# A change to a kernel

A Trainium2 kernel in Tile. Each change is traced through the code before it is run; then its result is given, and at the end why.

## The inputs

From the reference program:

~~~python
D_MODEL = 2048
BATCH = 1
SEQ = 256
DEPTH = 1
DEC_BATCH = 8
DEC_SEQ = 8
PAST_LEN = 2048
PAGE_SIZE = 128
N_META = 16
SSD_HEADS = 32
SSD_HEAD_DIM = 64
SSD_D_INNER = SSD_HEADS * SSD_HEAD_DIM
SSD_GROUPS = 2
SSD_STATE = 128
SSD_CONV = 4
SSD_CONV_DIM = SSD_D_INNER + 2 * SSD_GROUPS * SSD_STATE
ML_HEADS = 8
ML_QK_DIM = 128
ML_V_DIM = 256
ML_D_INNER = ML_HEADS * ML_V_DIM
MIX_WIDTH = SSD_D_INNER + ML_D_INNER
D_FF = 5632
FFN_CONV = 3
CHUNK = 128
EPS = 1e-6
IN_SIZES = [SSD_D_INNER,
            SSD_CONV_DIM,
            SSD_HEADS,
            ML_HEADS * ML_QK_DIM,
            ML_HEADS * ML_QK_DIM,
            ML_D_INNER,
            ML_HEADS,
            ML_HEADS,
            ML_D_INNER]
IN_COLS = int(sum(IN_SIZES))
IN_SPLITS = [int(s) for s in np.cumsum(IN_SIZES)[:-1]]
kernel_name = "hymba_ssd_mlstm_convffn_step"
_first_inputs = setup_inputs
_narrow_inputs = setup_inputs
~~~

The reference program's inputs, by name, type and shape:

~~~text
x_prompt: float32 [1, 256, 2048]
x_sample: float32 [8, 8, 2048]
state_ssd_conv: float32 [1, 8, 3, 2560]
state_ssd: float32 [1, 8, 32, 64, 128]
state_mlstm_C: float32 [1, 8, 8, 128, 256]
state_mlstm_n: float32 [1, 8, 8, 128]
state_mlstm_m: float32 [1, 8, 8]
state_ffn_conv: float32 [1, 8, 2, 11264]
meta_tokens: float32 [16, 2048]
norm1_w: float32 [1, 2048]
w_in: float32 [1, 2048, 10800]
ssd_conv_w: float32 [1, 4, 2560]
ssd_conv_b: float32 [1, 2560]
ssd_dt_bias: float32 [1, 32]
ssd_A_log: float32 [1, 32]
ssd_D: float32 [1, 32]
ssd_norm_w: float32 [1, 2048]
ml_i_bias: float32 [1, 8]
ml_f_bias: float32 [1, 8]
ml_norm_w: float32 [1, 2048]
w_out: float32 [1, 4096, 2048]
norm2_w: float32 [1, 2048]
w_up: float32 [1, 2048, 11264]
ffn_conv_w: float32 [1, 3, 11264]
ffn_conv_b: float32 [1, 11264]
w_down: float32 [1, 5632, 2048]
final_norm_w: float32 [2048]
~~~

## The kernel

This version passes the check below. Parts that the changes do not touch are left out, as marked.

~~~python
from contextlib import ExitStack
import numpy as np
import concourse.bass as bass
import concourse.tile as tile
from concourse import mybir
from concourse._compat import with_exitstack
F32 = mybir.dt.float32
F32R = mybir.dt.float32r
AF = mybir.ActivationFunctionType
ALU = mybir.AluOpType
ADD, SUB, MUL, MAX, MIN = ALU.add, ALU.subtract, ALU.mult, ALU.max, ALU.min
P = 128
WARM = 12
DM = 2048
KB = DM // P
NMETA = 16
TP = 272
NB, TS = 8, 8
T = TP + NB * TS
NP = 256
NQ = 322
ND = 320
DFF = 5632
KF = DFF // P
NU = 16
NH = 8
EPS = 1e-6
KSCALE = 128.0 ** -0.5
CH = [(0, 128), (128, 128), (256, 80)]
_W0 = [0, 41, 42]
_W1 = {t: i for i, t in enumerate(t for t in range(85) if t not in _W0)}
_CST = {}
_off = 0
for _n, _w in [("n1", KB), ("n2", KB), ("fw", KB), ("sn", KB), ("mn", KB), ("dcol", NU),
               ("bias", 1), ("sgn", 1), ("alog", 1), ("m0", NB), ("ind", NB),
               ("ident", P), ("ones", P), ("mask", P), ("mask2", 80),
               ("scw", 20 * 4), ("scb", 20), ("rst", T), ("fcw", 88 * 3), ("fcb", 88)]:
    _CST[_n] = (_off, _w)
    _off += _w
CW = _off
@with_exitstack
def hymba_kernel(ctx, tc, cst, xT, w0, w1, wo, wu, wd, shist, s0, c0n, fhist,
                 yT, conv_o, ssd_o, c_o, m_o, ffn_o):
    nc = tc.nc
    uid = [0]
    def tl(pool, shape, dt=F32, tag=None, **kw):
        uid[0] += 1
        return pool.tile(shape, dt, tag=tag, name=f"{tag}_{uid[0]}", **kw)
    const = ctx.enter_context(tc.tile_pool(name="const", bufs=1))
    wp = ctx.enter_context(tc.tile_pool(name="wp", bufs=3))
    blk = ctx.enter_context(tc.tile_pool(name="blk", bufs=82))
    dram = ctx.enter_context(tc.tile_pool(name="dram", bufs=1, space=bass.MemoryType.DRAM))
    pg = ctx.enter_context(tc.tile_pool(name="pg", bufs=3, space=bass.MemoryType.PSUM))
    def B(dt=F32):
        return tl(blk, [P, T], dt, tag="blk")
    def mm(out, lhsT, rhs, start=True, stop=True):
        nc.tensor.matmul(out, lhsT, rhs, start=start, stop=stop)
    def tt(out, a, b, op):
        nc.vector.tensor_tensor(out, a, b, op=op)
    def gt(out, a, b, op):
        nc.gpsimd.tensor_tensor(out, a, b, op=op)
    def stt(out, a, s, b, op0, op1):
        nc.vector.scalar_tensor_tensor(out, a, s, b, op0=op0, op1=op1)
    def act(out, a, f, **kw):
        nc.scalar.activation(out, a, f, **kw)
    def bank(pool, n, tag="g"):
        return tl(pool, [P, 512], tag=tag)[:, :n]
    ctx.enter_context(tc.manual_schedule(engines={mybir.EngineType.PE, mybir.EngineType.SP}))
    CA = _CST["rst"][0]
    cs = tl(const, [P, CA], tag="cs")
    nc.sync.dma_start(cs[:, 0:KB], cst[:, 0:KB])
    def C(name, i=0, n=None):
        o, w = _CST[name]
        return cs[:, o + i:o + (w if n is None else i + n)]
    x0 = [B() for _ in range(2)]
    for k, x in enumerate(x0):
        nc.scalar.dma_start(x, xT[k])
    eps = tl(const, [P, 1], tag="eps")
# ... lines 79 to 81 left out
    act(tl(const, [P, 1], tag="table"), eps, AF.Copy)
    pw = bank(pg, T)
    for _ in range(WARM):
        mm(pw, warm[:, :P], warm)
    KQV = lambda h: [37 + 6 * h + i for i in range(4)]
    OG = lambda h: [41 + 6 * h, 42 + 6 * h]
# ... lines 88 to 95 left out
    plan = []
    def planned(src, ks):
        ks = list(ks)
        for i in range(0, len(ks), 8):
            k0, k1 = ks[i], ks[min(i + 8, len(ks)) - 1] + 1
            plan.append((src[:, k0 * P:k1 * P], k1 - k0))
    AHEAD = 3
    FIRST = [1, 1] + [2] * 7
# ... lines 104 to 122 left out
        def load(self, i):
            while self.loaded <= min(i, len(plan) - 1):
                src, nk = plan[self.loaded]
                t = tl(wp, [P, 8 * P], tag="raw")
                nc.sync.dma_start(t[:, :nk * P], src)
                self.raw[self.loaded] = t
                self.loaded += 1
# ... lines 130 to 143 left out
        def next(self, nk):
            i = self.used
            self.used += 1
            assert plan[i][1] == nk
            self.split(i + 2)
            self.load(i + 5)
            return self.parts.pop(i)
    feed = Feed()
    gens = []
    def start(gen, half=1):
        gens.append((gen, half))
        next(gen)
    def tick(half=None):
        for g_ in list(gens):
            if None in (half, g_[1]) or half == g_[1]:
                try:
                    next(g_[0])
                except StopIteration:
                    gens.remove(g_)
    def gemm(ps, ks, rhs):
# ... lines 164 to 177 left out
        return ps
    def split(x, scale=None, hi=None, lo=None):
        n = x.shape[1]
        hi, lo = (B(F32R) if t is None else t for t in (hi, lo))
        hi, lo = hi[:, :n], lo[:, :n]
        if scale is None:
            act(hi, x, AF.Copy)
            tt(lo, x, hi.bitcast(F32), SUB)
        else:
            act(hi, x, AF.Identity, scale=scale)
            stt(lo, x, scale, hi.bitcast(F32), MUL, SUB)
        return hi, lo
    class SumSq:
        def __init__(self, n, name):
            self.n, self.name, self.acc = n, name, {}
        def add(self, x, eng=None, q=None):
            eng = eng or nc.gpsimd
            if eng not in self.acc:
                self.acc[eng] = tl(const, [P, T], tag=f"acc{len(self.acc)}")[:, :self.n]
                eng.tensor_tensor(self.acc[eng], x, x, op=MUL)
            else:
                q = (B() if q is None else q)[:, :self.n]
                eng.tensor_tensor(q, x, x, op=MUL)
                eng.tensor_tensor(self.acc[eng], self.acc[eng], q, op=ADD)
        def plus(self, q):
            eng = nc.vector
            if eng not in self.acc:
                self.acc[eng] = q
            else:
                tt(self.acc[eng], self.acc[eng], q, ADD)
        def sqrt(self, pool, r=None, tag="g"):
            ps = bank(pool, self.n, tag)
            accs = list(self.acc.values())
            for i, a_ in enumerate(accs):
                mm(ps, C("ones"), a_, start=i == 0, stop=i == len(accs) - 1)
            r = tl(const, [P, T], tag=self.name)[:, :self.n] if r is None else r
            act(r, ps, AF.Sqrt, scale=1.0 / DM, bias=eps)
            return r
        def rsqrt(self, *args):
            r = self.sqrt(*args)
            nc.vector.reciprocal(r, r)
            return r
# ... lines 220 to 223 left out
    for i, n in enumerate(FIRST):
        for x in [x0[k]] if k < 2 else [B() for _ in range(n)]:
            if k >= 2:
                nc.sync.dma_start(x, xT[k])
            a.append(split(x, C("n1", k, 1)))
            xs_in.append(x)
            k += 1
        feed.split(i)
    feed.split(len(FIRST))
    for k, x in enumerate(xs_in):
        if k % 4 == 0:
            ss.add(x)
        else:
            q = B()
            act(q, x, AF.Square)
            ss.plus(q)
    del xs_in
    nc.sync.dma_start(cs[:, KB:], cst[:, KB:CA])
    order = iter(order)
    def inproj(ti, n=T, pool=pg, tag="g"):
        assert next(order) == ti
        return gemm(bank(pool, n, tag), range(KB), a)
    with ExitStack() as pa:
        ca = pa.enter_context(tc.tile_pool(name="ca", reuse_waits="tile", bufs=1))
        pt = pa.enter_context(tc.tile_pool(name="pt", reuse_waits="tile", bufs=1, space=bass.MemoryType.PSUM))
        pm = pa.enter_context(tc.tile_pool(name="pm", reuse_waits="tile", bufs=2, space=bass.MemoryType.PSUM))
        pieces = [(0, 320, 16), (320, 322, 14), (322, 336, 0)]
        pch = [(0, 16), (16, 128), (144, 128)]
        copy = nc.vector.tensor_copy
        H = 32
        R = tl(const, [P, T], tag="R")
        Rh = tl(const, [P, T], tag="Rh")
        decs = tl(ca, [H, 10], tag="decs")
        decm = tl(ca, [NH, 10], tag="decm")
        mo = tl(ca, [NH, 9], tag="mo")
        dec = tl(ca, [P, 40, 10], tag="dec")
        colA = tl(ca, [P, 3, P], tag="colA")
        colB = tl(ca, [P, 3, 64], tag="colB")
        scr_s = tl(dram, [H, T], tag="scr_s")
        scr_m = tl(dram, [NH, 3, T], tag="scr_m")
        scr_d = tl(dram, [40, 10], tag="scr_d")
        sv = lambda t: t[:, NP:ND].rearrange("p (b t) -> p b t", b=NB)
        gates_done = []
        def gates(ps):
            sv = lambda t: t[:, TP:T].rearrange("p (b t) -> p b t", b=NB)
            def reorder(dst, src, eng):
                for c0, c1, t0 in pieces:
                    eng(dst[:, c0:c1], src[:, t0:t0 + c1 - c0])
            yield
            ss.rsqrt(pm, R, "st")
            nc.vector.tensor_scalar(Rh, R, 0.5, None, op0=MUL)
            u = B()
            for c0, c1, t0 in pieces:
                tt(u[:, t0:t0 + c1 - c0], ps[:, c0:c1], R[:, c0:c1], MUL)
            s = B()
            nc.vector.tensor_scalar(s, u, C("bias"), C("sgn"), op0=ADD, op1=MUL)
            ready.append(1)
            ab = B()
            act(ab, s, AF.Abs)
            e = B()
            act(e, ab, AF.Exp, scale=-1.0)
            rst = B()
            nc.sync.dma_start(rst, cst[:, CA:CA + T])
            ae = tl(ca, [P, 1], tag="ae")
            act(ae[:H], C("alog")[:H], AF.Exp)
            yield
            d2 = B()
# ... lines 291 to 299 left out
            for n in (13, 11, 9):
                stt(q, q, 1.0 / n, s2, ADD, MUL)
            yield
            for n in (7, 5, 3):
                stt(q, q, 1.0 / n, s2, ADD, MUL)
            stt(q, q, 1.0, sr, ADD, MUL)
            r0 = B()
            nc.vector.tensor_scalar(r0, s, 0.0, None, op0=MAX)
            sp = B()
            stt(sp, q, 2.0, r0, MUL, ADD)
            yield
# ... lines 311 to 332 left out
            IF = T2[:NH]
            tt(IF, ig, Fc, SUB)
            la = B()[:NH]
            for c, n in pch:
                nc.vector.tensor_scalar(la[:, c:c + n], IF[:, c:c + n], G1[:, c + n - 1:c + n], None, op0=ADD)
            tt(sv(la), sv(IF), sv(G1)[:, :, 7:8].to_broadcast([NH, NB, TS]), ADD)
            act(la, la, AF.Exp)
            copy(mo[:, 0:1], m[:, TP - 1:TP])
            copy(mo[:, 1:9], sv(m)[:, :, 7])
            nc.scalar.dma_start(m_o, mo)
            yield
            nc.vector.tensor_scalar(T2[32:40], la, KSCALE, None, op0=MUL)
            T2c = B()
            reorder(T2c[:64], T2[:64], copy)
            copy(decm[:, 0:2], wi[:, 143:272:128])
            copy(decm[:, 2:10], sv(wi)[:, :, 7])
            nc.scalar.dma_start(scr_d[H:H + NH], decm)
            for i in range(3):
                rt = B()[:NH]
                reorder(rt, rows[i], nc.gpsimd.tensor_copy)
                nc.scalar.dma_start(scr_m[:, i, :], rt)
            T1 = B()
            dA = B()
            nc.vector.tensor_scalar(dA[:H], sp[:H], ae[:H], -1.0, op0=MUL, op1=MUL)
            nc.vector.tensor_tensor_scan(T1[:H], rst[:H], dA[:H], 0.0, op0=MUL, op1=ADD)
            cum = T1[:H]
            copy(T1[H:2 * H], sp[:H])
            act(decs[:, 0:2], cum[:, 143:272:128], AF.Exp)
            act(decs[:, 2:10], sv(cum)[:, :, 7], AF.Exp)
            nc.scalar.dma_start(scr_d[0:H], decs)
            nc.scalar.dma_start(dec, scr_d.unsqueeze(0).to_broadcast([P, 40, 10]))
            yield
            ta = B()
            for c, n in pch:
                nc.vector.tensor_scalar(ta[:H, c:c + n], cum[:, c:c + n], cum[:, c + n - 1:c + n], -1.0,
                                        op0=SUB, op1=MUL)
            tt(sv(ta[:H]), sv(cum)[:, :, 7:8].to_broadcast([H, NB, TS]), sv(cum), SUB)
            act(T1[2 * H:3 * H], ta[:H], AF.Exp)
            tt(T1[3 * H:], T1[2 * H:3 * H], T1[H:2 * H], MUL)
            T1c = B()
            reorder(T1c, T1, nc.gpsimd.tensor_copy)
            nc.scalar.dma_start(scr_s, T1c[:H])
            yield
            yield
            yield
            pst = tl(pt, [P, 4, P], tag="tr")
            for c, (o, n) in enumerate(CH):
                nc.tensor.transpose(pst[:n, c, :64], T2c[:64, o:o + n], C("ident")[:64, :64])
            for c, (o, n) in enumerate(CH):
                copy(colB[:n, c, :], pst[:n, c, :64])
            yield
            pst = tl(pt, [P, 4, P], tag="tr")
            for c, (o, n) in enumerate(CH):
                nc.tensor.transpose(pst[:n, c, :], T1c[:, o:o + n], C("ident"))
            for c, (o, n) in enumerate(CH):
                copy(colA[:n, c, :], pst[:n, c, :])
            yield
            gates_done.append(1)
        ready = []
        first = [bank(pm, T, "nm"), bank(pg, NQ), bank(pg, NQ)]
        k = 0
        for n in FIRST:
            hi, lo = feed.next(3 * n)
            for i in range(3 * n):
                w, (ah, al), ps = slice(i * P, (i + 1) * P), a[k + i // 3], first[i % 3]
                n_ = ps.shape[1]
                mm(ps, hi[:, w], ah[:, :n_], start=k == 0 and i < 3, stop=False)
                mm(ps, hi[:, w], al[:, :n_], start=False, stop=False)
                mm(ps, lo[:, w], ah[:, :n_], start=False, stop=k + i // 3 == KB - 1)
            k += n
        start(gates(first[0]))
        def transpose3(src, evac):
            pst = tl(pt, [P, 4, P], tag="tr")
            for c, (o, n) in enumerate(CH):
                nc.tensor.transpose(pst[:n, c, :], src[:, o:o + n], C("ident"))
            evac(pst[:, 0:2, :], slice(0, P), slice(0, 2))
            evac(pst[:80, 2:3, :], slice(0, 80), slice(2, 3))
        onesr = tl(ca, [P, P], F32R, tag="onesr")
        nc.vector.tensor_copy(onesr, C("ones"))
        def total(ps, x):
            for i in range(2):
                mm(ps, onesr, x[i], start=i == 0, stop=i == 1)
        def spread(dst, src):
            nc.gpsimd.tensor_copy(dst[:, 0:4, 0:TS], sv(src)[:, 0:4])
            nc.gpsimd.tensor_copy(dst[:, 4:8, TS:2 * TS], sv(src)[:, 4:8])
        def read(cp, states, n):
            pc = bank(pm, n, "st")
            for b in range(NB):
                o = 32 * (b % 4)
                mm(pc[o:o + 32], cp[:, b, :], states[:, b, :n], start=b < 4, stop=b >= 4)
            return pc
        def turned(ys, pst=None):
            n = ys.shape[1] // P
            pst = tl(pt, [P, 4, P], tag="tr") if pst is None else pst
            for i in range(n):
                nc.tensor.transpose(pst[:, i, :], ys[:, i * P:(i + 1) * P], C("ident"))
            v = pst[:, :n, :].rearrange("p i (b u t) -> p i u b t", u=4, t=TS)
            return [v[:, i, :2] for i in range(n)]
        def stacked(d, x, second):
            act(d[0], x, AF.Copy)
            act(d[1 if second else 2], x, AF.Copy)
            tt(d[2 if second else 1], x, d[0].bitcast(F32), SUB)
        def stack(dst, src, n, second):
            for s in range(2):
                stacked([dst[32 * i:32 * i + 32, s, :n] for i in range(3)], src[32 * s:32 * s + 32, 2, :n], second)
        def mstack(dst, src, n, second):
            stacked([dst[32 * i:32 * i + 16, :n] for i in range(3)], src[64:80, 2, :n], second)
        def sb(t):
            return t.rearrange("p (s b t) -> p s b t", s=2, t=TS)
        def masked(dst, src):
            n = src.shape[2]
            gt(dst.rearrange("p (s r) n -> p s r n", s=2), src.bitcast(F32).unsqueeze(2).to_broadcast([96, 2, 4, n]),
               C("ind")[:96].rearrange("p (s r) -> p s r", s=2).unsqueeze(3).to_broadcast([96, 2, 4, n]), MUL)
# ... lines 446 to 450 left out
        nc.vector.tensor_scalar(mask2k, C("mask2"), KSCALE, None, op0=MUL)
        yml = [None] * KB
        og = {}
        WC = [(0, 128, 128), (128, 128, 128), (256, 80, 66)]
        steps = {-1: 99}
        def heads(ml, qps, h, kf, qf, v0, v1):
            while not gates_done or steps.get(h - 1, 0) < 9:
                yield
            for n, _ in enumerate(head(ml, qps, h, kf, qf, v0, v1)):
                steps[h] = n
                yield
        def head(ml, qps, h, kf, qf, v0, v1):
# ... lines 463 to 475 left out
            D = B()
# ... lines 477 to 488 left out
            W = B()
# ... lines 490 to 554 left out
            def update(bs):
                for b in bs:
                    pc = bank(pm, 258, "st")
                    mm(pc, km[:, b, :], vs_[:, b // 4, :])
                    stt(co[:, 1 + b, :], C0[:, b, :], dm[:, 2 + b:3 + b], pc[:, :257], MUL, ADD)
# ... lines 560 to 581 left out
            for i in range(2):
                while (h, i) not in og:
                    yield
                stt(yh[i], og.pop((h, i)), 1.0, yh[i], ADD, MUL)
                yml[2 * h + i] = split(yh[i])
        with tc.tile_pool(name="ml", reuse_waits="tile", bufs=1) as ml:
# ... lines 588 to 590 left out
            for t_ in qps + [kmt.bitcast(F32), vmt.bitcast(F32)]:
                nc.gpsimd.memset(t_, 0.0)
            def kqv(h):
                fe = []
                for i, ti in enumerate(KQV(h)):
                    n = NQ if i == 1 else T
                    ps = inproj(ti, n, *((pm, "nm") if h + i == 0 else ()))
                    f = B()[:, :n]
                    tt(f, ps, R[:, :n], MUL)
                    fe.append(f)
                start(heads(ml, qps, h, *fe), h % 2)
            def oevac(h, i, ps):
                while not ready:
                    yield
                o_ = B()[:, :NQ]
                tt(o_, ps, Rh[:, :NQ], MUL)
                act(o_, o_, AF.Tanh)
                og[h, i] = o_
                yield
            def ogate(h):
                for i, ti in enumerate(OG(h)):
                    start(oevac(h, i, inproj(ti, NQ)))
            for i in range(2):
                start(oevac(0, i, first[1 + i]))
            for x in stream:
                (ogate if x[0] == "o" else kqv)(int(x[1]))
            early = {ti: inproj(ti) for ti in (1,)}
            while gens:
                tick()
        yss = []
        sss = SumSq(NQ, "Rs")
        with tc.tile_pool(name="sd", reuse_waits="tile", bufs=1) as sd:
            bmt = tl(sd, [80, P], tag="bmt")
            nc.gpsimd.memset(bmt, 0.0)
            hist = tl(sd, [P, 20, 24], tag="hist")
            nc.sync.dma_start(hist, shist)
            cso = tl(sd, [P, 20, 27], tag="cso")
            cw = cs[:, _CST["scw"][0]:_CST["scw"][0] + 100]
            nc.vector.tensor_scalar(cw, cw, 0.5, None, op0=MUL)
            def padded(ti):
                pad = tl(sd, [P, 363], tag="pad", bufs=2)
                nc.gpsimd.memset(pad[:, 0:3], 0.0)
                pv = pad[:, 275:363].rearrange("p (b t) -> p b t", b=NB)
                nc.gpsimd.tensor_copy(pv[:, :, 0:3], hist[:, ti, :].rearrange("p (b t) -> p b t", b=NB))
                return pad
            def conv(pad, ps, ti, out, xs=None):
                pv = pad[:, 275:363].rearrange("p (b t) -> p b t", b=NB)
                tt(pad[:, 19:275], ps[:, :NP], R[:, :NP], MUL)
                tt(pv[:, :, 3:11], sv(ps), sv(R), MUL)
                tt(pad[:, 17:19], ps[:, 320:322], R[:, 320:322], MUL)
                tt(pad[:, 3:17], ps[:, 322:336], R[:, 322:336], MUL)
                c = tl(sd, [P, 363], tag="cv", bufs=2)
                act(c[:, :360], pad[:, 0:360], AF.Identity, scale=cw[:, 4 * ti:4 * ti + 1],
                    bias=cw[:, 80 + ti:81 + ti])
                nc.gpsimd.tensor_copy(cso[:, ti, 0:3], pad[:, 272:275])
                nc.gpsimd.tensor_copy(cso[:, ti, 3:27].rearrange("p (b t) -> p b t", b=NB), pv[:, :, 8:11])
                yield
                for j in range(1, 4):
                    stt(c[:, :360], pad[:, j:j + 360], cw[:, 4 * ti + j:4 * ti + j + 1], c[:, :360], MUL, ADD)
                th = tl(sd, [P, 363], tag="th")
                act(th[:, :360], c[:, :360], AF.Tanh)
                yield
                xs = B() if xs is None else xs
                out.append(xs)
                v = lambda t: t[:, 275:363].rearrange("p (b t) -> p b t", b=NB)[:, :, 0:8]
                stt(xs[:, :NP], th[:, 16:272], 1.0, c[:, 16:272], ADD, MUL)
                stt(sv(xs), v(th), 1.0, v(c), ADD, MUL)
                stt(xs[:, 320:322], th[:, 14:16], 1.0, c[:, 14:16], ADD, MUL)
                stt(xs[:, 322:336], th[:, 0:14], 1.0, c[:, 0:14], ADD, MUL)
            def zgate(ps, out):
                zs = B()[:, :NQ]
                tt(zs, ps, Rh[:, :NQ], MUL)
                zt = tl(sd, [P, 363], tag="zt")[:, :NQ]
                act(zt, zs, AF.Tanh)
                yield
                stt(zs, zt, 1.0, zs, ADD, MUL)
                out.append(zs)
            def group(bc, out):
                for _ in range(3):
                    yield
                bf, cf = bc
                pq = tl(pt, [P, 4, P], tag="tr").rearrange("p a b -> p (a b)")
                for c, (o, n, w) in enumerate(WC):
                    mm(pq[:n, o:o + w], bf[:, o:o + n], cf[:, o:o + w])
                cb = tl(sd, [P, T], tag="cb")
                tt(cb[:, :256].rearrange("p (c t) -> p c t", c=2),
                   pq[:, :256].rearrange("p (c t) -> p c t", c=2),
                   C("mask").unsqueeze(1).to_broadcast([P, 2, P]), MUL)
                tt(cb[:80, 256:NQ], pq[:80, 256:NQ], C("mask2")[:80, :66], MUL)
                cp = tl(sd, [P, NB, 32], tag="cp")
                nc.gpsimd.memset(cp, 0.0)
                spread(cp, cf)
                out += [cb, cf, cp]
                yield
                bt = tl(sd, [P, 3, P], tag="bt")
                transpose3(bf, lambda ap, r, c: copy(bt[r, c, :], ap))
                act(bmt[64:80], bt[64:80, 2, :], AF.Copy)
                out.append(bt)
            def unit(j, gc, pad, ps, zz):
                out = []
                cmb = tl(sd, [P, 2, T], tag="cmb", bufs=2)
                nc.sync.dma_start(cmb, scr_s[2 * j:2 * j + 2].unsqueeze(0).to_broadcast([P, 2, T]))
                yield from conv(pad, ps, j, out)
                xs = out[0]
                S0 = tl(sd, [P, NB, P], tag="S0", bufs=2)
                nc.sync.dma_start(S0, s0[j])
                yield
                cb, cf, cp = gc[:3]
                Dm = tl(sd, [P, 2, T], tag="Dm")
                hs = slice(2 * j, 2 * j + 2)
                for hh in range(2):
                    for c, (o, n, w) in enumerate(WC):
                        act(Dm[:n, hh, o:o + w], cmb[:n, hh, o:o + w], AF.Relu, scale=-1.0,
                            bias=colA[:n, c, 2 * j + hh:2 * j + hh + 1])
                act(Dm[:, :, :256], Dm[:, :, :256], AF.Exp, scale=-1.0)
                act(Dm[:80, :, 256:NQ], Dm[:80, :, 256:NQ], AF.Exp, scale=-1.0)
                tt(Dm[:, :, :256], Dm[:, :, :256], cb[:, None, :256].to_broadcast([P, 2, 256]), MUL)
                tt(Dm[:80, :, 256:NQ], Dm[:80, :, 256:NQ],
                   cb[:80, None, 256:NQ].to_broadcast([80, 2, 66]), MUL)
                yield
                bt = gc[3]
                xp = tl(sd, [P, 3, P], tag="xp")
                xw = tl(sd, [P, 3, P], tag="xw")
                def scaled(eng, dst, src, b, r, c):
                    n, k = src.shape[0], src.shape[1]
                    f = lambda t: t.rearrange("p c (h d) -> p c h d", h=2)
                    col = colA[r, c, b + 2 * j:b + 2 * j + 2].unsqueeze(3).to_broadcast([n, k, 2, 64])
                    eng.tensor_tensor(f(dst[r, c, :]), f(src), col, op=MUL)
                def evac(ap, r, c):
                    scaled(nc.vector, xp, ap, 32, r, c)
                    if c.start == 2:
                        scaled(nc.vector, xw, ap, 96, r, c)
                    else:
                        scaled(nc.gpsimd, xw, xp[r, c, :], 64, r, c)
                transpose3(xs, evac)
                xm = tl(sd, [64, 4, P], tag="xm")
                gt(xm, xw[:64, 2:3, :].to_broadcast([64, 4, P]),
                   C("ind")[:64, 0:4].unsqueeze(2).to_broadcast([64, 4, P]), MUL)
                yield
                E = tl(sd, [P, ND], tag="E")
                act(E[0:64], cmb[0:64, 0, :ND], AF.Exp)
                act(E[64:128], cmb[64:128, 1, :ND], AF.Exp)
                yield
                ys = tl(sd, [P, P], tag="ys")
                act(ys, read(cp, S0, P), AF.Copy)
                pi = bank(pm, NQ, "nm")
                for c, (o, n, w) in enumerate(WC):
                    for hh in range(2):
                        mm(pi[64 * hh:64 * hh + 64, o:o + w], xp[:n, c, 64 * hh:64 * hh + 64],
                           Dm[:n, hh, o:o + w])
                pp = bank(pm, 384, "st").rearrange("p (a b) -> p a b", a=3)
                mm(pp[:, 0, :], bmt, xw[:80, 2, :])
                mm(pp[:, 1, :], bt[:, 0, :], xw[:, 0, :])
                mm(pp[:, 2, :], bt[:, 1, :], xw[:, 1, :])
                S1 = tl(sd, [P, P], tag="S1")
                S2 = tl(sd, [P, P], tag="S2")
                so = tl(sd, [P, 9, P], tag="so")
                act(S1, pp[:, 0, :], AF.Copy)
                for hh in range(2):
                    d = slice(64 * hh, 64 * hh + 64)
                    stt(S2[:, d], S1[:, d], dec[:, 2 * j + hh, 0:1], pp[:, 1, d], MUL, ADD)
                for hh in range(2):
                    d = slice(64 * hh, 64 * hh + 64)
                    stt(so[:, 0, d], S2[:, d], dec[:, 2 * j + hh, 1:2], pp[:, 2, d], MUL, ADD)
                y = B()[:, :NQ]
                stt(y, xs[:, :NQ], C("dcol", j, 1), pi, MUL, ADD)
                S04 = S0.rearrange("p b (h d) -> p b h d", h=2)
                gt(S04, S04, dec[:, hs, 2:10].rearrange("p h b -> p b h").unsqueeze(3)
                   .to_broadcast([P, NB, 2, 64]), MUL)
                yield
                yield
                es = sb(E[:, NP:ND])
                pe = bank(pm, 512, "nm")
                tt(es, es, turned(ys, pe[:, 256:384].rearrange("p (a b) -> p a b", a=1))[0], MUL)
                mm(pe[:, 0:128], S1, cf[:, 0:128])
                mm(pe[:, 128:256], S2, cf[:, 128:256])
                tt(E[:, :256], E[:, :256], pe[:, :256], MUL)
                pps = [tl(pm, [P, 512], tag="st").rearrange("p (a b) -> p a b", a=4) for _ in range(2)]
                for i, pp in enumerate(pps):
                    rows = slice(32 * i, 32 * i + 32)
                    mm(pp, bt[rows, 2, :], xm[rows])
                for i, pp in enumerate(pps):
                    tt(so[:, 1 + 4 * i:5 + 4 * i, :], S0[:, 4 * i:4 * i + 4, :], pp, ADD)
                tt(y[:, :ND], y[:, :ND], E, ADD)
                gt(y, y, zz[0], MUL)
                sss.add(y, q=xs)
                yss[j] = y
                yield
                nc.sync.dma_start(ssd_o[j], so)
            yss = [None] * NU
            for g in range(2):
                bc, gc = [], []
                pad = padded(16 + g)
                start(conv(pad, (early.pop(1 + g) if 1 + g in early else inproj(1 + g)), 16 + g, bc))
                pad = padded(18 + g)
                ps = (early.pop(3 + g) if 3 + g in early else inproj(3 + g))
                start(conv(pad, ps, 18 + g, bc, tl(sd, [P, T], tag="cf")))
                start(group(bc, gc))
                for j in range(8 * g, 8 * g + 8):
                    zz = []
                    pad = padded(j)
                    start(unit(j, gc, pad, (early.pop(5 + 2 * j) if 5 + 2 * j in early else inproj(5 + 2 * j)), zz))
                    start(zgate(inproj(6 + 2 * j, NQ), zz))
            def finish():
                nc.sync.dma_start(conv_o, cso)
                for k in range(KB):
                    while yss[k] is None:
                        yield
                    yss[k] = split(yss[k], C("sn", k, 1))
                    if k % 4 == 3:
                        yield
            gens.append((finish(), 1))
            ml_half = lambda o, pool=pg: gemm(bank(pool, NQ), range(16, 32), [None] * 16 + yml)
            p2 = {o: ml_half(o) for o in range(AHEAD)}
            while gens:
                tick()
    blk2 = ctx.enter_context(tc.tile_pool(name="blk2", reuse_waits="tile", bufs=1))
    pbc = ctx.enter_context(ExitStack())
    tmp = pbc.enter_context(tc.tile_pool(name="tmp", reuse_waits="tile", bufs=2))
    pb = ctx.enter_context(tc.tile_pool(name="pb", reuse_waits="tile", bufs=5, space=bass.MemoryType.PSUM))
# ... lines 811 to 814 left out
    for o in range(KB):
        p1 = gemm(bank(pb, NQ), range(16), yss)
        if Rs is None:
            Rs = sss.rsqrt(pb)
        x = tl(tmp, [P, 338], tag="fpad")[:, :NQ]
        nc.sync.dma_start(x, xT[o][:, :NQ])
        if o + AHEAD < KB:
            p2[o + AHEAD] = ml_half(o + AHEAD, pb)
# ... lines 823 to 833 left out
    G = 4
    EAGER = 20
# ... lines 836 to 842 left out
    def up(ti):
        if ti not in ups:
            ups[ti] = gemm(bank(pg if ti % 2 else pb, NQ), range(KB), a2)
# ... lines 846 to 882 left out
    def lazy():
        for k in range(EAGER, KF):
            g_, gs[k] = gs[k], None
            gs[k] = split(g_, hi=tl(blk2, [P, NQ], F32R, tag=old.pop()) if old else None)
            if k % 3 == 1:
                yield
# ... lines 889 to 892 left out
    out = ctx.enter_context(tc.tile_pool(name="out", reuse_waits="tile", bufs=1))
# ... lines 894 to 904 left out
    sq = tl(const, [P, T], tag="R")[:, :ND]
    rs = tl(const, [P, T], tag="Rs2")[:, :ND]
    sums = []
# ... lines 908 to 912 left out
    for c, pn in zip(halves, sums):
        tt(hb[:, c], ps[:, c], hb[:, c], ADD)
        tt(sq[:, c], hb[:, c], hb[:, c], MUL)
        mm(pn, C("ones"), sq[:, c], start=False)
        act(rs[:, c], pn, AF.Sqrt, scale=1.0 / DM, bias=eps)
    nc.vector.tensor_scalar(yb[:, :, KB - 1, :], hb.rearrange("p (s n) -> p s n", s=2), C("fw", KB - 1, 1), None,
                            op0=MUL)
    for i, c in enumerate(halves):
        nc.vector.reciprocal(rs[:, c], rs[:, c])
        for o, n in [(0, 6), (6, 6), (12, 4)] if i == 0 else [(0, 6), (6, 5), (11, 3), (14, 2)]:
            y = yb[:, i, o:o + n, :]
            tt(y, y, rs[:, c].unsqueeze(1).to_broadcast([P, n, half]), MUL)
            nc.sync.dma_start(yT[:, i, o:o + n, :], y)
_OUTS = [("yT", (P, 2, KB, ND // 2)), ("conv_o", (P, 20, 27)), ("ssd_o", (NU, P, 9, P)),
         ("c_o", (NH, P, 9, 257)), ("m_o", (NH, 9)), ("ffn_o", (P, 88, 18))]
def _layout(i):
    f = {k: np.asarray(v) for k, v in i.items()}
    x = np.concatenate([f["x_prompt"][0], f["x_sample"].reshape(NB * TS, DM),
                        f["meta_tokens"][14:], f["meta_tokens"][:14]], 0)
    d = {"xT": x.T.reshape(KB, P, T)}
    cst = np.zeros((P, CW), np.float32)
    def put(name, v, rows=P):
        o, w = _CST[name]
        cst[:rows, o:o + w] = v.reshape(rows, w)
    for name, key in [("n1", "norm1_w"), ("n2", "norm2_w"), ("fw", "final_norm_w"),
                      ("sn", "ssd_norm_w"), ("mn", "ml_norm_w")]:
        put(name, f[key].reshape(KB, P).T)
    put("dcol", np.repeat(f["ssd_D"].reshape(NU, 2), 64, axis=1).T)
    b = np.zeros(P, np.float32)
    b[:32], b[32:40], b[64:72] = f["ssd_dt_bias"][0], f["ml_i_bias"][0], f["ml_f_bias"][0]
    put("bias", b)
    sgn = np.ones(P, np.float32)
    sgn[64:] = -1
    put("sgn", sgn)
    put("alog", f["ssd_A_log"][0], 32)
    put("m0", f["state_mlstm_m"][0].T, NH)
    seq = np.arange(P) % 64 // 8
    put("ind", (seq[:, None] % 4 == np.arange(NB)[None] % 4).astype(np.float32))
    put("ident", np.eye(P, dtype=np.float32))
    put("ones", np.ones((P, P), np.float32))
    put("mask", np.triu(np.ones((P, P), np.float32)))
    sq = np.concatenate([seq[:64], np.full(16, NB)])
    pos = np.concatenate([np.arange(64) % 8, [14, 15], np.arange(14)])
    put("mask2", ((sq[:, None] == sq[None]) & (pos[:, None] <= pos[None])).astype(np.float32), 80)
    rst = np.ones(T, np.float32)
    rst[[0, 16, 144] + [TP + TS * k for k in range(NB)]] = 0
    put("rst", np.tile(rst, (P, 1)))
    put("scw", f["ssd_conv_w"][0].T.reshape(20, P, 4).transpose(1, 0, 2))
    put("scb", f["ssd_conv_b"][0].reshape(20, P).T)
    fidx = np.arange(2 * KF).reshape(2, KF).T.reshape(-1)
    put("fcw", f["ffn_conv_w"][0].T.reshape(88, P, 3)[fidx].transpose(1, 0, 2))
    put("fcb", f["ffn_conv_b"][0].reshape(88, P)[fidx].T)
    d["cst"] = cst
    w = f["w_in"][0]
    sp = np.cumsum([0, 2048, 2560, 32, 1024, 1024, 2048, 8, 8, 2048])
    z, xbc, dt, q, k, v, ii, ff, o = [w[:, sp[n]:sp[n + 1]] for n in range(9)]
    gate = np.zeros((DM, P), np.float32)
    gate[:, :32], gate[:, 32:40], gate[:, 64:72] = dt, ii, ff
    tiles = [gate] + [xbc[:, 2048 + P * n:2176 + P * n] for n in range(4)]
    for j in range(NU):
        tiles += [xbc[:, P * j:P * j + P], z[:, P * j:P * j + P]]
    for h in range(NH):
        tiles += [k[:, P * h:P * h + P], q[:, P * h:P * h + P],
                  v[:, 256 * h:256 * h + P], v[:, 256 * h + P:256 * h + 256],
                  o[:, 256 * h:256 * h + P], o[:, 256 * h + P:256 * h + 256]]
    d["w0"] = np.stack([tiles[t].reshape(KB, P, P) for t in _W0]).transpose(2, 1, 0, 3).reshape(P, -1)
    d["w1"] = np.stack([tiles[t].reshape(KB, P, P).transpose(1, 0, 2).reshape(P, DM) for t in _W1])
    def tiled(w):
        kk, n = w.shape[0] // P, w.shape[1] // P
        return w.reshape(kk, P, n, P).transpose(2, 1, 0, 3).reshape(n, P, kk * P)
    d["wo"] = tiled(f["w_out"][0])
    d["wu"] = tiled(f["w_up"][0])[fidx]
    d["wd"] = tiled(f["w_down"][0])
    d["shist"] = f["state_ssd_conv"][0].reshape(NB, 3, 20, P).transpose(3, 2, 0, 1).reshape(P, 20, 24)
    d["s0"] = f["state_ssd"][0].reshape(NB, NU, P, P).transpose(1, 3, 0, 2)
    d["c0n"] = np.concatenate([f["state_mlstm_C"][0], f["state_mlstm_n"][0][..., None]], -1).transpose(1, 2, 0, 3)
    d["fhist"] = f["state_ffn_conv"][0].reshape(NB, 2, 88, P)[:, :, fidx].transpose(3, 2, 0, 1).reshape(P, 88, 16)
    return {n: np.ascontiguousarray(a) for n, a in d.items()}, fidx
_INS = ["cst", "xT", "w0", "w1", "wo", "wu", "wd", "shist", "s0", "c0n", "fhist"]
def kernel(**inputs):
# ... lines 993 to 996 left out
    args = [nc.dram_tensor(f"in_{n}", d[n].shape, F32, kind="ExternalInput").ap() for n in _INS]
    args += [nc.dram_tensor(f"out_{n}", s, F32, kind="ExternalOutput").ap() for n, s in _OUTS]
# ... lines 999 to 1003 left out
    yp, ys = y[:NP][None], y[NP:].reshape(NB, TS, DM)
# ... lines 1005 to 1012 left out
    return tuple(np.ascontiguousarray(a) for a in out)
~~~

## The check

Each version is built for the chip and then run in the instruction-level simulator with its race detector on. The run must end, and the outputs must be finite and agree with the reference within bounds. A version can fail by a data race, a semaphore race, a deadlock, NaN or inf, wrong values, a read of memory that it has not written, or a refusal by the build. The simulator fills memory that was never written with NaN and refuses most reads of bytes that still belong to an earlier tile. Tile gives a tile its slot at its first write; tiles of one tag take their slots in the order in which the code first writes them, while other ready work may be reordered; a deadlock over slots is found when the kernel is built. The race detector takes semaphore waits and drains, with what follows from them, as order. Queue order serves between TensorE's matmuls and transposes, except in the row-tile case below; on another engine it does not order a compute instruction's write after an earlier compute instruction's read, whatever the distance. It also counts as data races, when nothing orders them, two engines on one PSUM bank and 32-partition quadrant, reads included; two matmuls from different row tiles of one tiling mode into one bank and quadrant; and two Pool instructions in which different Q7 cores both read or both write the same 16 partitions, the cores being counted from each operand's start partition. A wait on an engine's compute instruction covers its earlier compute instructions. Most reads of SBUF or PSUM bytes last written under another tensor's name are refused, padding included.

## Change 1, to the kernel above

~~~diff
--- before.py
+++ after.py
@@ -34,6 +34,7 @@
 for _n, _w in [("n1", KB), ("n2", KB), ("fw", KB), ("sn", KB), ("mn", KB), ("dcol", NU),
                ("bias", 1), ("sgn", 1), ("alog", 1), ("m0", NB), ("ind", NB),
                ("ident", P), ("ones", P), ("mask", P), ("mask2", 80),
+               ("mask3", 66), ("ind2", 2), ("meta", 1),
                ("scw", 20 * 4), ("scb", 20), ("rst", T), ("fcw", 88 * 3), ("fcb", 88)]:
     _CST[_n] = (_off, _w)
     _off += _w
@@ -264,6 +265,12 @@
         scr_d = tl(dram, [40, 10], tag="scr_d")
         sv = lambda t: t[:, NP:ND].rearrange("p (b t) -> p b t", b=NB)
         gates_done = []
+        def grouped(pool, x, tag):
+            v = x[:, NP:T]
+            g = tl(pool, [P, T], tag=tag)[:, :P] if pool is blk else tl(pool, [P, P], tag=tag)
+            act(g.rearrange("p (g t) -> p g t", g=4), bass.AP(v.tensor, v.offset, [list(v.ap[0]), [16, 4], [1, 32]]),
+                AF.Copy)
+            return [x[:, 0:128], x[:, 128:256], g]
         def gates(ps):
             sv = lambda t: t[:, TP:T].rearrange("p (b t) -> p b t", b=NB)
             def reorder(dst, src, eng):
@@ -372,6 +379,7 @@
             T1c = B()
             reorder(T1c, T1, nc.gpsimd.tensor_copy)
             nc.scalar.dma_start(scr_s, T1c[:H])
+            T1g = grouped(blk, T1c, "blk")
             yield
             yield
             yield
@@ -382,10 +390,9 @@
                 copy(colB[:n, c, :], pst[:n, c, :64])
             yield
             pst = tl(pt, [P, 4, P], tag="tr")
-            for c, (o, n) in enumerate(CH):
-                nc.tensor.transpose(pst[:n, c, :], T1c[:, o:o + n], C("ident"))
-            for c, (o, n) in enumerate(CH):
-                copy(colA[:n, c, :], pst[:n, c, :])
+            for c in range(3):
+                nc.tensor.transpose(pst[:, c, :], T1g[c], C("ident"))
+            copy(colA, pst[:, 0:3, :])
             yield
             gates_done.append(1)
         ready = []
@@ -620,8 +627,13 @@
         yss = []
         sss = SumSq(NQ, "Rs")
         with tc.tile_pool(name="sd", reuse_waits="tile", bufs=1) as sd:
-            bmt = tl(sd, [80, P], tag="bmt")
-            nc.gpsimd.memset(bmt, 0.0)
+            bmt = tl(sd, [P, P], tag="bmt")
+            WS = [(0, 128), (128, 128), (256, 66)]
+            def transposed(src):
+                pst = tl(pt, [P, 4, P], tag="tr")
+                for c in range(3):
+                    nc.tensor.transpose(pst[:, c, :], src[c], C("ident"))
+                return pst[:, 0:3, :]
             hist = tl(sd, [P, 20, 24], tag="hist")
             nc.sync.dma_start(hist, shist)
             cso = tl(sd, [P, 20, 27], tag="cso")
@@ -669,22 +681,23 @@
                 for _ in range(3):
                     yield
                 bf, cf = bc
+                bg = grouped(sd, bf, "xg")
                 pq = tl(pt, [P, 4, P], tag="tr").rearrange("p a b -> p (a b)")
-                for c, (o, n, w) in enumerate(WC):
-                    mm(pq[:n, o:o + w], bf[:, o:o + n], cf[:, o:o + w])
+                for c, (o, w) in enumerate(WS):
+                    mm(pq[:, o:o + w], bg[c], cf[:, o:o + w])
                 cb = tl(sd, [P, T], tag="cb")
                 tt(cb[:, :256].rearrange("p (c t) -> p c t", c=2),
                    pq[:, :256].rearrange("p (c t) -> p c t", c=2),
                    C("mask").unsqueeze(1).to_broadcast([P, 2, P]), MUL)
-                tt(cb[:80, 256:NQ], pq[:80, 256:NQ], C("mask2")[:80, :66], MUL)
+                tt(cb[:, 256:NQ], pq[:, 256:NQ], C("mask3"), MUL)
                 cp = tl(sd, [P, NB, 32], tag="cp")
                 nc.gpsimd.memset(cp, 0.0)
                 spread(cp, cf)
                 out += [cb, cf, cp]
                 yield
                 bt = tl(sd, [P, 3, P], tag="bt")
-                transpose3(bf, lambda ap, r, c: copy(bt[r, c, :], ap))
-                act(bmt[64:80], bt[64:80, 2, :], AF.Copy)
+                copy(bt, transposed(bg))
+                nc.vector.tensor_scalar(bmt, bt[:, 2, :], C("meta"), None, op0=MUL)
                 out.append(bt)
             def unit(j, gc, pad, ps, zz):
                 out = []
@@ -695,37 +708,31 @@
                 S0 = tl(sd, [P, NB, P], tag="S0", bufs=2)
                 nc.sync.dma_start(S0, s0[j])
                 yield
+                xg = grouped(sd, xs, "xg")
                 cb, cf, cp = gc[:3]
                 Dm = tl(sd, [P, 2, T], tag="Dm")
                 hs = slice(2 * j, 2 * j + 2)
                 for hh in range(2):
-                    for c, (o, n, w) in enumerate(WC):
-                        act(Dm[:n, hh, o:o + w], cmb[:n, hh, o:o + w], AF.Relu, scale=-1.0,
-                            bias=colA[:n, c, 2 * j + hh:2 * j + hh + 1])
-                act(Dm[:, :, :256], Dm[:, :, :256], AF.Exp, scale=-1.0)
-                act(Dm[:80, :, 256:NQ], Dm[:80, :, 256:NQ], AF.Exp, scale=-1.0)
-                tt(Dm[:, :, :256], Dm[:, :, :256], cb[:, None, :256].to_broadcast([P, 2, 256]), MUL)
-                tt(Dm[:80, :, 256:NQ], Dm[:80, :, 256:NQ],
-                   cb[:80, None, 256:NQ].to_broadcast([80, 2, 66]), MUL)
+                    for c, (o, w) in enumerate(WS):
+                        act(Dm[:, hh, o:o + w], cmb[:, hh, o:o + w], AF.Relu, scale=-1.0,
+                            bias=colA[:, c, 2 * j + hh:2 * j + hh + 1])
+                act(Dm[:, :, :NQ], Dm[:, :, :NQ], AF.Exp, scale=-1.0)
+                tt(Dm[:, :, :NQ], Dm[:, :, :NQ], cb[:, None, :NQ].to_broadcast([P, 2, NQ]), MUL)
                 yield
                 bt = gc[3]
                 xp = tl(sd, [P, 3, P], tag="xp")
                 xw = tl(sd, [P, 3, P], tag="xw")
-                def scaled(eng, dst, src, b, r, c):
-                    n, k = src.shape[0], src.shape[1]
+                def scaled(eng, dst, src, b, c):
                     f = lambda t: t.rearrange("p c (h d) -> p c h d", h=2)
-                    col = colA[r, c, b + 2 * j:b + 2 * j + 2].unsqueeze(3).to_broadcast([n, k, 2, 64])
-                    eng.tensor_tensor(f(dst[r, c, :]), f(src), col, op=MUL)
-                def evac(ap, r, c):
-                    scaled(nc.vector, xp, ap, 32, r, c)
-                    if c.start == 2:
-                        scaled(nc.vector, xw, ap, 96, r, c)
-                    else:
-                        scaled(nc.gpsimd, xw, xp[r, c, :], 64, r, c)
-                transpose3(xs, evac)
-                xm = tl(sd, [64, 4, P], tag="xm")
-                gt(xm, xw[:64, 2:3, :].to_broadcast([64, 4, P]),
-                   C("ind")[:64, 0:4].unsqueeze(2).to_broadcast([64, 4, P]), MUL)
+                    k = c.stop - c.start
+                    col = colA[:, c, b + 2 * j:b + 2 * j + 2].unsqueeze(3).to_broadcast([P, k, 2, 64])
+                    eng.tensor_tensor(f(dst[:, c, :]), f(src), col, op=MUL)
+                ap = transposed(xg)
+                scaled(nc.vector, xw, ap[:, 2:3, :], 96, slice(2, 3))
+                scaled(nc.vector, xp, ap, 32, slice(0, 3))
+                scaled(nc.gpsimd, xw, xp[:, 0:2, :], 64, slice(0, 2))
+                xm = tl(sd, [P, 2, P], tag="xm")
+                gt(xm, xw[:, 2:3, :].to_broadcast([P, 2, P]), C("ind2").unsqueeze(2).to_broadcast([P, 2, P]), MUL)
                 yield
                 E = tl(sd, [P, ND], tag="E")
                 act(E[0:64], cmb[0:64, 0, :ND], AF.Exp)
@@ -734,12 +741,11 @@
                 ys = tl(sd, [P, P], tag="ys")
                 act(ys, read(cp, S0, P), AF.Copy)
                 pi = bank(pm, NQ, "nm")
-                for c, (o, n, w) in enumerate(WC):
+                for c, (o, w) in enumerate(WS):
                     for hh in range(2):
-                        mm(pi[64 * hh:64 * hh + 64, o:o + w], xp[:n, c, 64 * hh:64 * hh + 64],
-                           Dm[:n, hh, o:o + w])
+                        mm(pi[64 * hh:64 * hh + 64, o:o + w], xp[:, c, 64 * hh:64 * hh + 64], Dm[:, hh, o:o + w])
                 pp = bank(pm, 384, "st").rearrange("p (a b) -> p a b", a=3)
-                mm(pp[:, 0, :], bmt, xw[:80, 2, :])
+                mm(pp[:, 0, :], bmt, xw[:, 2, :])
                 mm(pp[:, 1, :], bt[:, 0, :], xw[:, 0, :])
                 mm(pp[:, 2, :], bt[:, 1, :], xw[:, 1, :])
                 S1 = tl(sd, [P, P], tag="S1")
@@ -761,14 +767,15 @@
                 yield
                 es = sb(E[:, NP:ND])
                 pe = bank(pm, 512, "nm")
-                tt(es, es, turned(ys, pe[:, 256:384].rearrange("p (a b) -> p a b", a=1))[0], MUL)
+                yt = turned(ys, pe[:, 256:384].rearrange("p (a b) -> p a b", a=1))[0]
                 mm(pe[:, 0:128], S1, cf[:, 0:128])
                 mm(pe[:, 128:256], S2, cf[:, 128:256])
                 tt(E[:, :256], E[:, :256], pe[:, :256], MUL)
+                tt(es, es, yt, MUL)
                 pps = [tl(pm, [P, 512], tag="st").rearrange("p (a b) -> p a b", a=4) for _ in range(2)]
-                for i, pp in enumerate(pps):
+                for i in (0, 2, 1, 3):
                     rows = slice(32 * i, 32 * i + 32)
-                    mm(pp, bt[rows, 2, :], xm[rows])
+                    mm(pps[i // 2][:, 2 * (i % 2):2 * (i % 2) + 2, :], bt[rows, 2, :], xm[rows])
                 for i, pp in enumerate(pps):
                     tt(so[:, 1 + 4 * i:5 + 4 * i, :], S0[:, 4 * i:4 * i + 4, :], pp, ADD)
                 tt(y[:, :ND], y[:, :ND], E, ADD)
@@ -954,6 +961,12 @@
     sq = np.concatenate([seq[:64], np.full(16, NB)])
     pos = np.concatenate([np.arange(64) % 8, [14, 15], np.arange(14)])
     put("mask2", ((sq[:, None] == sq[None]) & (pos[:, None] <= pos[None])).astype(np.float32), 80)
+    row = 16 * (np.arange(P) // 32) + np.arange(P) % 32
+    own = (np.arange(P) % 32 < 16) | (row >= 64)
+    m2 = (sq[:, None] == sq[None]) & (pos[:, None] <= pos[None])
+    put("mask3", (m2[row] & own[:, None])[:, :66].astype(np.float32))
+    put("ind2", (np.arange(P)[:, None] % 32 // 8 == np.arange(2)[None]).astype(np.float32))
+    put("meta", (row >= 64).astype(np.float32) * (np.arange(P) >= 112))
     rst = np.ones(T, np.float32)
     rst[[0, 16, 144] + [TP + TS * k for k in range(NB)]] = 0
     put("rst", np.tile(rst, (P, 1)))
~~~

### Trace

1. The hunks, in order.
- `_CST` gains mask3 (66), ind2 (2), meta (1) ahead of scw, so `cs` and `CA` grow by 69 columns.
- New `grouped`: a ScalarE copy of four overlapping 32-column windows of `x[:, 256:336]` into a [128,128] tile (tag blk or xg).
- `gates`: `T1g` added; `colA` is filled from three full transposes in pool pt, tag tr.
- `bmt` becomes [128,128] and loses its memset; `WS` and `transposed` are new.
- `group`: `bg` (tag xg); `pq`, `cb`, `bt` use 128 rows; `bmt` is written by VectorE.
- `unit`: `xg` (tag xg); `Dm`, `xp`, `xw` use 128 rows; `xm` becomes [128,2,128].
- `pi` and `pp` matmuls contract over 128 rows.
- `tt(es, es, yt, MUL)` moves behind the two `pe` matmuls.
- The `pps` matmuls go from two to four, order (0, 2, 1, 3), two banks of pm tag st.
- `_layout` fills the three new constants.

2. Does the hand-built pattern stay inside its row? It is `[list(v.ap[0]), [16, 4], [1, 32]]` from column 256. The last element is 256 + 48 + 31 = 335, and T = 336. Dim 0 is kept and the later steps are below a row. Position p of `g` holds column 256 + 16·(p//32) + p%32, which equals 256 + `row` in `_layout`.

3. Are columns 256 to 335 written before `grouped` reads them? `T1c`: `reorder` covers (0,320), (320,322), (322,336) on 128 partitions, and the call follows it. `xs` and `bf`: `conv` writes `:NP`, `sv`, `320:322`, `322:336`. In `unit`, `yield from conv` has ended. In `group`, the call sits right after `bf, cf = bc`; `conv` appends to `out` and issues its four writes with no yield between, so an unpackable `bc` is a written one.

4. Masks. `own` keeps p%32 < 16 in each quadrant (rows 0-15, 16-31, 32-47, 48-63) plus any row ≥ 64. Row ≥ 64 needs 16·(p//32) + p%32 ≥ 64: quadrant 2 reaches 32 + 31 = 63, so only p = 112..127 qualifies, rows 64..79. Each of the 80 rows is owned once. `meta` is 1 on p ≥ 112 only, so `bmt` selects the 16 meta rows and is written whole. `ind2` column 0 marks p%32 in 0..7, column 1 marks 8..15, and the duplicate rows get 0. For quadrant i these are sequences 2i and 2i+1.

5. `Dm` on the duplicate rows is `Exp` of minus a `Relu`, at most 1, times a zero mask: finite. `WS` covers 0..322 = NQ, so `act(Dm[:, :, :NQ], ...)` reads written bytes only. `cb` is written over `:256` and `256:NQ` on 128 partitions. `colA` is written whole by `copy(colA, pst[:, 0:3, :])`. `xw` slot 2 comes from VectorE with columns 96.., slots 0 and 1 from GpSimd reading `xp` in SBUF. `gt(xm, ...)` has SBUF operands that all start at partition 0.

6. Does the single xg slot deadlock? `bg` is first written in `group`; its last reader is `transposed(bg)` one yield later. The next xg write is in `unit` after `conv`'s two yields and one more. `gemm` is partly left out, so the tick count is not visible; `group` is started first and needs three yields plus one, while `unit` reads `gc[3]` one yield after `xg`. If `xg` were traced before `transposed(bg)`, the `xg` copy would wait for that transpose, which needs only the tr slot, released by the VectorE `cb` products. No cycle shows unless TensorE work depending on `xg` stood ahead; `transposed(xg)` comes after `bt = gc[3]`, hence after `transposed(bg)`. That line closes it.

7. `pe`: a transpose into columns 256:384, then matmuls into 0:128 and 128:256, all full 128 rows, each with `start=True`. The Trainium skill, PSUM — Partial Sum Buffer, states that the start flag clears bits over the bank but leaves the data readable. `yt` is therefore intact when `tt(es, es, yt, MUL)` reads it, after all three TensorE writes.

8. The four `pps` matmuls, by hand:
- i = 0: rows 0:32, `pps[0][:, 0:2]`, columns 0..255 of bank X.
- i = 2: rows 64:96, `pps[1][:, 0:2]`, columns 0..255 of bank Y.
- i = 1: rows 32:64, `pps[0][:, 2:4]`, columns 256..511 of bank X.
- i = 3: rows 96:128, `pps[1][:, 2:4]`, columns 256..511 of bank Y.
Values: `pps[0]` gets sequences 0..3 and `pps[1]` 4..7, matching `so[:, 1 + 4 * i:5 + 4 * i, :]`. Each matmul is a single group, so cleared bits do no harm.

9. Are the row tiles legal? The Trainium skill, TensorE: Matmul & The Clock Gate, gives the row position as the start partition of both operands, at 0, 32, 64 or 96. `bt[rows, 2, :]` and `xm[rows]` share their start. Starts 64 and 96 are new here and are in that list.

10. Do two row tiles share a bank and quadrant? `bt[rows, 2, :]` is [32,128], so every output spans 128 partitions, all four quadrants. i = 0 (row tile 0) and i = 1 (row tile 32) both write bank X; i = 2 (tile 64) and i = 3 (tile 96) both write bank Y. All four have the same 32×128 shape, so one tiling mode. Before the change each `pp` took one matmul: tile 0 into X, tile 32 into Y.

11. Does anything order i = 1 after i = 0? Their columns are disjoint, so no data dependency links them. Their inputs `bt` and `xm` were written before either. No other engine touches `pps` between them: the `tt` into `so` follows all four. The loop holds no drain, wait or manual edge; the order (0, 2, 1, 3) only places one matmul of a third row tile between them. Tile gives two TensorE instructions on one bank queue order only, and the check states that queue order does not serve across row tiles. The Trainium skill, PSUM — Partial Sum Buffer, says different row tiles may not use one bank at once, that software must synchronise them, and that disjoint columns of a bank still collide. The pair is an unordered bank conflict.

12. Space: per partition `cs` +276 B, xg +512 B, `xm` −1024 B, `bmt` unchanged; one more live blk tile of 82 in `gates`. PSUM tags are unchanged.

13. Weighing. Steps 2 to 9 and 12 close. Step 11 holds on every schedule and is met in `unit` j = 0 at the third `pps` matmul, `pps[0][:, 2:4, :]` from rows 32:64 against `pps[0][:, 0:2, :]` from rows 0:32; the fourth repeats it on bank Y. A slot shortage or a refusal at build would come earlier but no printed line shows one. The expected first failure is a data race, a PSUM bank conflict between row tiles.

Verdict before the run: it fails with a data race (chance of passing: 12 in 100).

### Result

The version failed with a data race.

~~~text
PsumBankConflict: PSUM bank conflict (core 0): PE WRITE(st_1033_5633) and the earlier PE WRITE(st_1033_5633) both use PSUM bank 7, partitions 0-31, and nothing orders them: the earlier instruction is PE instruction #3114 and engine PE is only synchronized with PE instructions through #3062. PSUM collision: two Tensor Engine matmuls from different row tiles (stationary operands at SBUF partitions 0 and 32, tiling mode 32x128) write the same PSUM bank quadrant (partitions 0-127 and 0-127) without ordering. The PE array runs different row tiles of one tiling mode concurrently; on trn2 this is NRT error 1004 (PSUM_COLLISION) at 4 or more fp32 columns per matmul and silently wrong sums at 1-2 columns.
Prior Instruction I-5635 :  PE Matmult out=[dt.float32@st_1033_5633_set:[[512, 128], [1, 256]]] in=[dt.float32@xm_998_5426_set:[[256, 32], [1, 256]], dt.float32@bt_979_5323_set+256:[[384, 32], [1, 128]]] start_tensor_calc=True stop_tensor_calc=True tile_size=(32, 128) tile_position=(0, 0) 
Current Instruction I-5637 :  PE Matmult out=[dt.float32@st_1033_5633_set+256:[[512, 128], [1, 256]]] in=[dt.float32@xm_998_5426_set+8192:[[256, 32], [1, 256]], dt.float32@bt_979_5323_set+12544:[[384, 32], [1, 128]]] start_tensor_calc=True stop_tensor_calc=True tile_size=(32, 128) tile_position=(32, 0)  update:S[PE_49]+=3
~~~

## Trying a fix

Step 11 of the trace found this fault. I-5635 at tile_position (0, 0) and I-5637 at (32, 0), both 32x128, are its i = 0 and i = 1 matmuls into `pps[0]`, here `st_1033_5633` in bank 7. PE is synchronized with itself only through #3062, short of #3114.

~~~diff
--- before.py
+++ after.py
@@ -773,10 +773,9 @@
                 tt(E[:, :256], E[:, :256], pe[:, :256], MUL)
                 tt(es, es, yt, MUL)
-                pps = [tl(pm, [P, 512], tag="st").rearrange("p (a b) -> p a b", a=4) for _ in range(2)]
-                for i in (0, 2, 1, 3):
+                for i in range(4):
                     rows = slice(32 * i, 32 * i + 32)
-                    mm(pps[i // 2][:, 2 * (i % 2):2 * (i % 2) + 2, :], bt[rows, 2, :], xm[rows])
-                for i, pp in enumerate(pps):
-                    tt(so[:, 1 + 4 * i:5 + 4 * i, :], S0[:, 4 * i:4 * i + 4, :], pp, ADD)
+                    pp = bank(pm, 256, "st").rearrange("p (a b) -> p a b", a=2)
+                    mm(pp, bt[rows, 2, :], xm[rows])
+                    tt(so[:, 1 + 2 * i:3 + 2 * i, :], S0[:, 2 * i:2 * i + 2, :], pp, ADD)
                 tt(y[:, :ND], y[:, :ND], E, ADD)
                 gt(y, y, zz[0], MUL)
~~~

Each row tile gets its own `st` tile. With two slots, a later matmul takes a bank only after the VectorE `tt` that read the earlier tile, and that `tt` waited for the earlier matmul, so the pair is ordered. No PSUM is added. Sequences 2i and 2i + 1 land in `so[:, 1 + 2 * i:3 + 2 * i, :]`. The new waits depend on `S0` and `so`, both ready from earlier work. A left-out reader of `colA` or a later fault remains the main risk. Chance of passing: 86 in 100.

The patched version passed the check.

The run confirms that the patched kernel builds without a slot deadlock, shows no race and gives right values; it was not run on a chip. The patch cures the fault, for the i = 2 and i = 3 pair too. It gives up the order (0, 2, 1, 3) and some overlap: the i = 2 and i = 3 matmuls now wait for VectorE's reads, and through them for GpSimd's scaling of `S0`. The forecast's left-out reader of `colA` was a guess.

## Why change 1 failed

The rule is the one step 11 cites: different row tiles of one tiling mode may not write one bank and quadrant unsynchronised, disjoint columns or not, and queue order does not serve between them. Before the change each row tile had its own `pp`, hence its own bank, so the missing order did no harm. A chip would be harmed: with 256 fp32 columns per matmul, overlapping writes end in error 1004 (not run on a chip).

The trace in hindsight. Steps 10 and 11 decided it, and they hold: from step 8's enumeration they find row tiles 0 and 32 in one bank with queue order only, and step 13 named the pair reported, the third `pps` matmul against the first. Step 6 left the tick counts open because `gemm` is partly left out; the runs settle only its question of a deadlock, since the build found none. The build refused neither the hand-built pattern nor the row starts 64 and 96. The second conflict, tiles 64 and 96 in `pps[1]`, was not reported before the run stopped.

To carry over. When a change splits a matmul into 32-row slices of its operands, list each slice's start partition against its PSUM tile and output partitions: two different row tiles of one tiling mode that write one bank and quadrant with no synchronisation between them can collide even at disjoint columns, and neither their place in the queue nor a matmul of the same tiling mode put between them orders them.
